# A change to a kernel

A Trainium2 kernel in Tile. Each change is traced through the code before it is run; then its result is given, and at the end why.

## The inputs

From the reference program:

~~~python
D_MODEL = 2048
BATCH = 1
SEQ = 512
DEPTH = 2
EPS = 1e-6
GLA_HEADS = 4
GLA_DK = D_MODEL // 16
GLA_DV = D_MODEL // 8
GLA_LOWRANK = 16
GLA_TAU = 16.0
GLA_CHUNK = 64
FOX_HEADS = 8
FOX_DH = D_MODEL // 16
FOX_W = FOX_HEADS * FOX_DH
FOX_BLOCK = 128
S5_WIDTH = D_MODEL
S5_GROUP_CH = 16
S5_GROUPS = S5_WIDTH // S5_GROUP_CH
S5_STATE = 64
N_EVEN = (DEPTH + 1) // 2
N_ODD = DEPTH // 2
AB_SIZES = (GLA_HEADS * GLA_DK, GLA_HEADS * GLA_DK, GLA_HEADS * GLA_DV, GLA_LOWRANK, GLA_HEADS * GLA_DV,
            FOX_W, FOX_W, FOX_W, FOX_HEADS, FOX_W)
AB_IN = sum(AB_SIZES)
MIX_W = GLA_HEADS * GLA_DV + FOX_W
NORM_EPS = 1e-6
BLOCK = 128
LRU_WIDTH = 1024
LRU_BLOCKS = 8
LRU_BLOCK_DIM = LRU_WIDTH // LRU_BLOCKS
CONV_WIDTH = 4
LRU_C = 8.0
SWA_Q_HEADS = 16
SWA_KV_HEADS = 2
SWA_HEAD_DIM = 64
SWA_GROUP = SWA_Q_HEADS // SWA_KV_HEADS
SWA_WIDTH = SWA_Q_HEADS * SWA_HEAD_DIM
SWA_KV_WIDTH = SWA_KV_HEADS * SWA_HEAD_DIM
WINDOW = 128
EVEN_IN = sum(EVEN_SPLITS)
MLA_V = 128
def setup_inputs(seed=0):
    out = dict(first_inputs(seed))
    for name, value in second_inputs(seed + 1).items():
        if name != "x":
            out[name + "_2"] = value
    return out
def setup_inputs(seed=0):
    import zlib
    import numpy as np
    out = dict(_drawn_inputs(seed))
    spreads = {}
    factors = {'ab_norm_g': 5.398,
     'gla_alpha_b': 8.0,
     'gla_head_g': 8.0,
     'fox_f_b': 4.986,
     'c_norm_g': 8.0,
     's5_lambda_re': 64.0,
     's5_lambda_im': 35.216,
     's5_log_step': 36.8,
     's5_b_re': 49.52,
     's5_b_im': 49.832,
     's5_c_re': 49.848,
     's5_c_im': 49.424,
     'glu_b': 8.0,
     'final_norm_g': 4.814,
     'l0_gate_x_b_2': 24.819,
     'l0_gate_a_b_2': 38.659,
     'l0_sinks_2': 8.0,
     'l1_q_norm_2': 8.0,
     'l1_kv_norm_2': 8.0,
     'l1_lambda_q1_2': 8.0,
     'l1_lambda_q2_2': 3.821,
     'l1_subln_2': 29.61}
    for name, (base, spread) in spreads.items():
        noise = np.random.default_rng([zlib.crc32(name.encode()), seed]).standard_normal(out[name].shape)
        drawn = base * np.exp(spread * noise) if base else spread * noise
        out[name] = __import__('jax').numpy.asarray(drawn.astype(out[name].dtype))
    for name, factor in factors.items():
        out[name] = (out[name] * factor).astype(out[name].dtype)
    return out
~~~

## The kernel

This version passes the check below. Parts that the changes do not touch are left out, as marked.

~~~python
import math
from contextlib import ExitStack, contextmanager
import numpy as np
import concourse.bacc as bacc
import concourse.bass as bass
import concourse.tile as tile
from concourse import mybir
from concourse.bass_utils import run_bass_kernel_spmd
F32 = mybir.dt.float32
F32R = mybir.dt.float32r
BF16 = mybir.dt.bfloat16
I32 = mybir.dt.int32
U8 = mybir.dt.uint8
AF = mybir.ActivationFunctionType
ALU = mybir.AluOpType
AX = mybir.AxisListType
PSUM = bass.MemoryType.PSUM
DRAM = bass.MemoryType.DRAM
P = 128
S = 512
D = 2048
KT = D // P
EPS = 1e-6
NEG = -1e30
LEVELS = (1, 2, 4, 8, 16, 32, 64)
LAMBDA_INIT = 0.8 - 0.6 * math.exp(-0.3)
def shape_constants():
# ... lines 28 to 30 left out
    prev = np.where(i[None, :] <= i[:, None], np.float32(NEG), np.float32(0)).astype(np.float32)
    half = 32
    freq = np.power(np.float32(10000.0), -np.arange(half, dtype=np.float32) / np.float32(half)).astype(np.float32)
    ang = (np.arange(S, dtype=np.float32)[None, :] * freq[:, None]).astype(np.float32)
    cos, sin = np.cos(ang).astype(np.float32), np.sin(ang).astype(np.float32)
# ... lines 36 to 39 left out
    for s in LEVELS:
        q = np.arange(64)
        blk, off = q // s, q % s
        kb, ko = i // (2 * s), i % (2 * s)
        masks.append((kb[:, None] == blk[None, :]) & (ko[:, None] < s))
    lm = np.concatenate(masks + [np.eye(P, dtype=bool)], 1).astype(np.float32)
    return {
# ... lines 47 to 50 left out
COLS = (("ab_g", "ab_norm_g"), ("head_g", "gla_head_g"), ("alpha_b", "gla_alpha_b"), ("c_g", "c_norm_g"),
# ... lines 52 to 54 left out
def layout(inputs):
# ... lines 56 to 58 left out
    for name, key in COLS:
        if key in a:
            v = a.pop(key).reshape(-1, P)
            cols.append(v)
            where[name] = (n, len(v))
            n += len(v)
# ... lines 65 to 72 left out
        bc = np.zeros((16, 2, 64, 896), b.dtype)
# ... lines 74 to 84 left out
class Net:
    def __init__(self, nc, tc, ctx, I, col):
# ... lines 87 to 89 left out
        self.cp = en(tc.tile_pool(name="cp", bufs=1))
        self.sp = en(tc.tile_pool(name="sp", bufs=1))
        self.pp = en(tc.tile_pool(name="pp", bufs=1, space=PSUM))
        self.dp = en(tc.tile_pool(name="dp", bufs=1, space=DRAM))
        self.BUFS = dict(wraw=3, whl=4, ha=8, hb=3, hc=4, vs=4, wk=4, wt=2, ge=2, pt=2, bc=2, tk=4, sm=8, smb=2,
                         rawa=8, rawb=8, hl=16)
        self.PSB = dict(pj=4, sc=2, tr=1, po=1)
        self.dma = nc.sync
        self.setup()
    def name(self, tag):
        self.n += 1
        return f"{tag}{self.n}"
    def t(self, tag, shape, dtype=F32):
        return self.sp.tile(shape, dtype, name=self.name(tag), tag=tag, bufs=self.BUFS.get(tag, 1))
    def wk(self, tag="wk"):
        return self.t(tag, [P, S])
    def ps(self, tag):
        return self.pp.tile([P, S], F32, name=self.name(tag), tag=tag, bufs=self.PSB[tag])
    def hd(self, tag, dtype=F32):
        return self.t(tag, [P, S], dtype)
    def raw(self, kt):
        return self.hd("rawa" if kt < 8 else "rawb")
    def act(self, out, in_, func=AF.Copy, **kw):
        return self.nc.scalar.activation(out, in_, func, **kw)
    def tt(self, out, a, b, op, eng=None):
        return (eng or self.nc.vector).tensor_tensor(out, a, b, op=op)
    def stt(self, out, a, s, b, op0, op1, **kw):
        return self.nc.vector.scalar_tensor_tensor(out, a, s, b, op0=op0, op1=op1, **kw)
    def ts(self, out, a, s1, s2=None, op0=ALU.mult, op1=None, eng=None):
        e = eng or self.nc.vector
        if op1 is None:
            return e.tensor_scalar(out, a, s1, None, op0=op0)
        return e.tensor_scalar(out, a, s1, s2, op0=op0, op1=op1)
    def mm(self, out, l, r, start=True, stop=True):
        return self.nc.tensor.matmul(out, l, r, start=start, stop=stop)
    def tr(self, out, in_):
        k = in_.shape[0]
        return self.nc.tensor.transpose(out, in_, self.ident[:k, :k])
    @contextmanager
    def after(self, instructions):
        with ExitStack() as st:
            for i in instructions:
                st.enter_context(self.tc.issue_after(i.ins))
            yield
    def setup(self):
        nc, I, cp = self.nc, self.I, self.cp
        self.ident = cp.tile([P, P], F32, name="ident")
        self.dma.dma_start(self.ident, I["cf"][:, 0:128])
        stage = self.t("wk", [P, S])
        self.dma.dma_start(stage[:, 0:384], I["cf"][:, 128:512])
        self.identb = cp.tile([P, P], BF16, name="identb")
        nc.vector.tensor_copy(self.identb, self.ident)
        self.maskb = cp.tile([P, 3, P], BF16, name="maskb")
        nc.vector.tensor_copy(self.maskb.rearrange("p a b -> p (a b)"), stage[:, 0:384])
        self.ones = cp.tile([P, 1], F32, name="ones")
        nc.vector.memset(self.ones, 1.0)
        self.onesr = cp.tile([P, P], F32R, name="onesr")
        self.act(self.onesr, self.ones.to_broadcast([P, P]))
        self.mhalf = cp.tile([P, 4], F32, name="mhalf")
        nc.gpsimd.memset(self.mhalf, -0.5)
        n = I["cols"].shape[1]
        self.cols = cp.tile([P, n], F32, name="cols")
        with self.tc.high_priority(offset=2000):
            nc.scalar.dma_start(self.cols, I["cols"])
    def c(self, name, i=0):
        o = self.col[name][0] + i
        return self.cols[:, o:o + 1]
    def cs(self, name):
        o, n = self.col[name]
        return self.cols[:, o:o + n]
    def split(self, dst_hi, dst_lo, src, g=None):
        if g is None:
            self.act(dst_hi, src)
            self.tt(dst_lo, src, dst_hi.bitcast(F32), ALU.subtract)
        else:
            self.act(dst_hi, src, scale=g)
            self.stt(dst_lo, src, g, dst_hi.bitcast(F32), ALU.mult, ALU.subtract)
    def split_all(self, raws, gname=None, perm=False):
        out = []
        for kt, src in enumerate(raws):
            h = self.t("hl", [P, 2, S], F32R)
            hi, lo = h[:, 0], h[:, 1]
            if perm:
                src = src.rearrange("p (n t) -> p t n", t=4)
                hi = hi.rearrange("p (t n) -> p t n", t=4)
                lo = lo.rearrange("p (t n) -> p t n", t=4)
            self.split(hi, lo, src, gname and gname(kt))
            out.append(h)
        return lambda kt, part: out[kt][:, part]
    CW = 256
    def wpiece(self, src, k0, n, ncol):
        shape = [2, self.CW] if ncol <= self.CW else [1, ncol]
        with self.tc.high_priority(offset=600):
            raw = self.t("wraw", [P] + shape)
            src(k0, n, raw)
            whl = self.t("whl", [P, 2] + shape, F32R)
            self.split(whl[:, 0, 0:n, 0:ncol], whl[:, 1, 0:n, 0:ncol], raw[:, 0:n, 0:ncol])
        return whl
    def wcols(self, w, *segs):
        def src(k0, n, dst):
            o = 0
            for c0, wd in segs:
                self.dma.dma_start(dst[:, 0:n, o:o + wd],
                                   w[k0 * P:(k0 + n) * P, c0:c0 + wd].rearrange("(k p) f -> p k f", p=P))
                o += wd
        return src
    PARTS = ((0, 0), (0, 1), (1, 0))
    def chunkF(self, h, nk, src, ncol, evac):
        nf = ncol // P
        pts = [self.ps("pj") for _ in range(nf)]
        for k0 in range(0, nk, 2):
            n = min(2, nk - k0)
            whl = self.wpiece(src, k0, n, ncol)
            for f in range(nf):
                fs = slice(f * P, (f + 1) * P)
                for j in range(n):
                    kt = k0 + j
                    for m, (a, b) in enumerate(self.PARTS):
                        self.mm(pts[f], whl[:, a, j, fs], h(kt, b),
                                start=(kt == 0 and m == 0), stop=(kt == nk - 1 and m == 2))
                if k0 + n == nk:
                    evac(f, pts[f])
    def chunkT(self, h, nk, src, ncol, evac):
        pts = [self.ps("pj") for t in range(4)]
        step = 2 if ncol <= self.CW else 1
        for k0 in range(0, nk, step):
            n = min(step, nk - k0)
            whl = self.wpiece(src, k0, n, ncol)
            for t in range(4):
                tsl = slice(t * P, (t + 1) * P)
                for j in range(n):
                    kt = k0 + j
                    for m, (a, b) in enumerate(self.PARTS):
                        self.mm(pts[t][:, 0:ncol], h(kt, a)[:, tsl], whl[:, b, j, 0:ncol],
                                start=(kt == 0 and m == 0), stop=(kt == nk - 1 and m == 2))
                if k0 + n == nk:
                    evac(t, pts[t][:, 0:ncol])
    def projF(self, h, nk, w, c0, ncol, evac):
        for o in range(0, ncol, self.CW):
            self.chunkF(h, nk, self.wcols(w, (c0 + o, min(self.CW, ncol - o))), min(self.CW, ncol - o),
                        lambda f, ps, o=o: evac(o // P + f, ps))
    def bcast(self, tok, bc=None, tag="tr"):
        parts = self.t("tk", [P, 2, 4], F32R)
        self.split(parts[:, 0], parts[:, 1], tok)
        pb = self.ps(tag)
        for i in range(2):
            dg = self.hd("wt", F32R)
            self.tt(dg.rearrange("p (t m) -> p t m", t=4),
                    self.ident.unsqueeze(1).to_broadcast([P, 4, P]),
                    parts[:, i].bitcast(F32).unsqueeze(2).to_broadcast([P, 4, P]), ALU.mult)
            self.mm(pb, self.onesr, dg, start=(i == 0), stop=(i == 1))
        if bc is None:
            bc = self.t("bc", [P, S])
        self.act(bc, pb)
        return bc
    def colsum(self, accs, perm=False, tag="tr"):
        accs = accs if isinstance(accs, list) else [accs]
        pt = self.ps(tag)
        for t in range(4):
            for i, acc in enumerate(accs):
                av = acc.rearrange("p (n t) -> p t n", t=4) if perm else acc.rearrange("p (t n) -> p t n", t=4)
                self.mm(pt[:, t:t + 1], av[:, t], self.ones, start=(i == 0), stop=(i == len(accs) - 1))
        return pt[:, 0:4]
    def rsqrt(self, ss, dim, mul=None):
        m = self.t("tk", [P, 4])
        if mul is None:
            self.ts(m, ss, 1.0 / dim, EPS, ALU.mult, ALU.add)
        else:
            self.stt(m, ss, 1.0 / dim, mul, ALU.mult, ALU.mult)
            self.ts(m, m, EPS, None, ALU.add)
        r = self.t("tk", [P, 4])
        self.nc.gpsimd.tensor_tensor(r, m, self.mhalf, op=ALU.pow)
        return r
    def sumsq(self, raws):
        acc = self.t("acc", [P, S])
        for kt, r in enumerate(raws):
            self.square_into(acc, r, kt == 0)
        return acc
    def square_into(self, acc, x, first):
        if first:
            self.act(acc, x, AF.Square)
        else:
            q = self.wk("wt")
            self.act(q, x, AF.Square)
            self.tt(acc, acc, q, ALU.add, eng=self.nc.gpsimd)
    def silu2(self, ps, bc, out=None):
        g = self.wk("ge")
        self.tt(g, ps, bc, ALU.mult)
        th = self.wk("ge")
        self.act(th, g, AF.Tanh, scale=0.5)
        out = th if out is None else out
        self.stt(out, th, 1.0, g, ALU.add, ALU.mult)
        return out
    def new_mix(self):
        self.mix, self.first = [None] * KT, {}
    def mixt(self, kt):
        if self.mix[kt] is None:
            self.mix[kt] = self.raw(kt)
        return self.mix[kt]
    def gate(self, kt0, bc):
        def evac(f, ps):
            m = self.mixt(kt0 + f)
            if kt0 + f in self.first:
                s2 = self.silu2(ps, bc)
                self.stt(m, s2, 0.5, m, ALU.mult, ALU.mult)
            else:
                self.first[kt0 + f] = True
                self.silu2(ps, bc, m)
        return evac
    def put(self, kt, o, col=None, row=None):
        m = self.mixt(kt)
        gated = kt in self.first
        self.first[kt] = True
        if col is not None:
            dst = self.wk() if gated else m
            self.stt(dst, o, col, row, ALU.mult, ALU.mult)
            o = dst
        elif not gated:
            self.act(m, o)
        if gated:
            self.stt(m, o, 0.5, m, ALU.mult, ALU.mult)
    def load_x(self, x):
        raws, self.xd = [], []
        for kt in range(KT):
            self.xd.append(x[kt * P:(kt + 1) * P])
            r = self.raw(kt)
            with self.tc.high_priority(offset=540 - 8 * kt):
                self.dma.dma_start(r, self.xd[kt])
            raws.append(r)
        return raws
    def store_x(self, kt, r):
        d = self.dp.tile([P, S], F32, name=self.name("xd"), tag=f"xd{kt}", bufs=2)
        self.dma.dma_start(d, r)
        self.xd[kt] = d
    def w_out(self, h, w, perm=False, fac=None, fold=None, store=True, beside=None):
        raws = []
        accs = [self.t("acc", [P, S])]
        acc2 = self.t("acc2", [P, S]) if fold else None
# ... lines 328 to 355 left out
        return raws, accs, acc2
    def norm(self, acc, perm=False):
        tok = self.rsqrt(self.colsum(acc, perm, "sc"), D)
        return tok, self.bcast(tok, tag="sc")
    def final_out(self, raws, acc, gname, out):
        bc = self.norm(acc)[1]
        for kt, r in enumerate(raws):
            o = self.hd(("ha", "hc")[kt % 2])
            if kt % 3 == 1:
                self.act(r, r, scale=self.c(gname, kt))
                self.tt(o, r, bc, ALU.mult, eng=self.nc.gpsimd)
            else:
                self.stt(o, r, self.c(gname, kt), bc, ALU.mult, ALU.mult)
            (self.nc.sync if kt % 2 else self.nc.scalar).dma_start(out[kt * P:(kt + 1) * P], o)
    def transpose_into(self, pt, t, probs, n, eng):
        pb = self.ps("tr")
        for a in range(n):
            self.tr(pb[:, a * P:(a + 1) * P], probs[:, a * P:(a + 1) * P])
        o = t * (t + 1) // 2 * P
        if eng:
            self.act(pt[:, o:o + n * P], pb[:, 0:n * P])
        else:
            self.nc.vector.tensor_copy(pt[:, o:o + n * P], pb[:, 0:n * P])
    def softmax_tile(self, n, scores, scale, bias=None, rowmul=None):
        w = n * P
        pb = self.ps("sc")
        scores(pb[:, 0:w])
        st = self.t("sm", [P, 4])
        mx, nm, sums, r = [st[:, i:i + 1] for i in range(4)]
        pr = self.wk()
        if bias is None:
            self.nc.vector.tensor_reduce(mx, pb[:, 0:w], axis=AX.X, op=ALU.max)
            self.ts(nm, mx, -scale)
            self.act(pr[:, 0:w], pb[:, 0:w], AF.Exp, scale=scale, bias=nm, accum_out=sums)
        else:
            self.nc.vector.tensor_tensor_reduce(
                out=pr[:, 0:w], in0=pb[:, 0:w], in1=bias[:, 0:w], scale=scale, scalar=-3e38,
                op0=ALU.add, op1=ALU.max, accum_out=mx)
            self.ts(nm, mx, -1.0)
            self.act(pr[:, 0:w], pr[:, 0:w], AF.Exp, bias=nm, accum_out=sums)
        self.nc.vector.reciprocal(r, sums)
        return pr, r
    def causal_scores(self, t, pairs):
        def scores(pb):
            w = pb.shape[1]
            for i, (q, k) in enumerate(pairs):
                self.mm(pb, q[:, t * P:(t + 1) * P], k[:, 0:w], start=(i == 0), stop=False)
            self.mm(pb[:, w - P:w], self.identb, self.maskb[:, 1], start=False, stop=True)
        return scores
    def pv(self, pt, v):
        po = self.ps("po")
        for t in range(4):
            o = t * (t + 1) // 2 * P
            for kt in range(t + 1):
                self.mm(po[:, t * P:(t + 1) * P], v(kt), pt[:, o + kt * P:o + (kt + 1) * P],
                        start=(kt == 0), stop=(kt == t))
        return po
    def layer_ab(self, raws, beside=None):
# ... lines 414 to 416 left out
        tok, bc = self.norm(self.sumsq(raws))
# ... lines 418 to 423 left out
        def ev_q(f, ps):
            gq[f] = self.hd("ha")
            self.stt(gq[f], ps, dh ** -0.5, bc, ALU.mult, ALU.mult)
        def ev_k(f, ps):
            gk[f] = self.hd("ha")
            self.tt(gk[f], ps, bc, ALU.mult)
# ... lines 430 to 437 left out
        fb = self.cp.tile([40, 1], F32, name="fb")
# ... lines 439 to 441 left out
        def ev_v(slab):
            def e(t, ps):
                self.act(slab[:, t], ps[:, 0:256], scale=tok[:, t:t + 1])
            return e
        def gla_v(hh):
            gv[hh] = self.t("vs", [P, 4, 256])
            self.chunkT(h, KT, self.wcols(w, (ov + 256 * hh, 256)), 256, ev_v(gv[hh]))
# ... lines 449 to 452 left out
        def ev_n(t, ps):
            for a, b, n in ((0, 256, 16), (32, 272, 8)):
                self.ts(sn[:, t, a:a + n], ps[:, b:b + n], tok[:, t:t + 1])
            self.tr(pn[0:40, t * P:(t + 1) * P], sn[:, t])
            ev_v(gv[0])(t, ps)
# ... lines 458 to 463 left out
        for hh in range(4):
# ... lines 465 to 476 left out
        order.append(self.act(zf[zr], zf[zr], AF.Exp, scale=-1.0))
# ... lines 478 to 480 left out
        for hh in range(4):
# ... lines 482 to 486 left out
        cd = self.dp.tile([8, S], F32, name="cdecay")
        self.dma.dma_start(cd, zf[zr])
        B = lmt[:, 144:176].rearrange("p (h c) -> p h c", h=4)
        for hh in range(4):
            nc.vector.tensor_copy(B[:, hh], gb[hh][:, 63::64])
        OF = lmt[:, 176:272].rearrange("p (l h c) -> p l h c", l=3, h=4)
# ... lines 493 to 506 left out
        def gla_scores(hh):
            q, k, b = gq[hh], gk[hh], gb[hh]
            at = self.t("pt", [P, 1280])
            AD = at[:, 0:512]
# ... lines 511 to 572 left out
            ats[hh] = at
        def gla_out(hh):
            at = ats[hh]
            AD, A1, A2 = at[:, 0:512], at[:, 512:768], at[:, 768:1280]
# ... lines 577 to 598 left out
        def fox_in(g2):
            q, k = [None] * 2, [None] * 2
            def mk(lst):
                def e(f, ps):
                    lst[f] = self.hd("ha")
                    self.tt(lst[f], ps, bc, ALU.mult)
                return e
            self.projF(h, KT, w, fq + g2 * 256, 256, mk(q))
            self.projF(h, KT, w, fk + g2 * 256, 256, mk(k))
            v = self.t("vs", [P, 4, 256])
            self.chunkT(h, KT, self.wcols(w, (fv + g2 * 256, 256)), 256, ev_v(v))
            foxes[g2] = q, k, v
# ... lines 611 to 624 left out
        def gates(kt0, n):
            self.projF(h, KT, w, (og + kt0 * P) if kt0 < 8 else (fg + (kt0 - 8) * P), n * P, self.gate(kt0, bc))
        beside = beside or (lambda i: None)
        def gla_q(i):
            self.projF(h, KT, w, oq + 256 * i, 256, lambda f, ps: ev_q(2 * i + f, ps))
            self.projF(h, KT, w, ok + 256 * i, 256, lambda f, ps: ev_k(2 * i + f, ps))
# ... lines 631 to 659 left out
    def s5_params(self):
        nc, I, A = self.nc, self.I, ALU
        H = 64
        slab = self.t("vs", [P, 16, H])
        used = [0]
        def T(n):
            used[0] += 1
            return slab[:, used[0] - 1]
# ... lines 668 to 678 left out
        self.tt(a, lr, st, A.mult, eng=g)
        self.tt(th, li, st, A.mult, eng=g)
# ... lines 681 to 697 left out
        self.tt(s2, s2, s2, A.mult, eng=g)
        self.ts(s2, s2, 2.0, eng=g)
# ... lines 700 to 706 left out
        self.ts(t, em, 1.0, None, A.add, eng=g)
        self.ts(k, a, -1.0, None, A.is_ge, eng=g)
        nc.vector.copy_predicated(mag, k.bitcast(I32), t)
        M = self.t("vs", [P, 13, H])
        N = [M[:, i] for i in range(13)]
        L = lambda m, part: N[2 * (m - 1) + part]
        x, y = T("x"), T("y")
        self.tt(L(1, 0), mag, co, A.mult, eng=g)
        self.tt(L(1, 1), mag, si, A.mult, eng=g)
        def cmul(dr, di, ar, ai, br, bi):
            self.tt(x, ar, br, A.mult, eng=g)
            self.tt(y, ai, bi, A.mult, eng=g)
            self.tt(dr, x, y, A.subtract, eng=g)
            self.tt(x, ar, bi, A.mult, eng=g)
            self.tt(y, ai, br, A.mult, eng=g)
            self.tt(di, x, y, A.add, eng=g)
# ... lines 723 to 726 left out
        self.tt(nr, em, co, A.mult, eng=g)
        self.tt(nr, nr, s2, A.subtract, eng=g)
        ni = L(1, 1)
        self.tt(x, lr, lr, A.mult, eng=g)
        self.tt(y, li, li, A.mult, eng=g)
        self.tt(den, x, y, A.add, eng=g)
        nc.vector.reciprocal(den, den)
        self.tt(x, nr, lr, A.mult, eng=g)
        self.tt(y, ni, li, A.mult, eng=g)
        self.tt(x, x, y, A.add, eng=g)
        self.tt(N[8], x, den, A.mult, eng=g)
        self.tt(x, ni, lr, A.mult, eng=g)
        self.tt(y, nr, li, A.mult, eng=g)
        self.tt(x, x, y, A.subtract, eng=g)
        self.tt(N[9], x, den, A.mult, eng=g)
        W = self.t("hc", [P, 2, 3, H])
        for s_ in range(3):
            cmul(W[:, 0, s_], W[:, 1, s_], N[8], N[9], L(3 - s_, 0), L(3 - s_, 1))
        self.wtab = self.dp.tile([16, 2, 4, 2, 4, 64], F32, name="s5w")
        for half in range(2):
# ... lines 747 to 759 left out
        self.tt(x, mag, mag, A.mult, eng=g)
        self.tt(N[10], x, x, A.mult, eng=g)
# ... lines 762 to 798 left out
        tb = self.dp.tile([16, P, 236], F32, name="s5tab")
# ... lines 800 to 810 left out
    def s5_batch_params(self, b):
        nc, I, A = self.nc, self.I, ALU
        g = nc.gpsimd
        M = self.t("smb", [P, 40])
        self.dma.dma_start(M, self.s5tab[b][:, 196:236])
        X1 = self.t("vs", [P, 1024])
        Y = self.t("vs", [P, 1024])
        u0, u1, X3 = Y[:, 512:768], Y[:, 768:1024], X1[:, 896:1008]
        BP = X1[:, 0:256].rearrange("p (i q c) -> p i q c", i=2, q=4)
        CP = X1[:, 256:384].rearrange("p (i q c) -> p i q c", i=2, q=4)
        BT = X1[:, 384:896].rearrange("p (i f) -> p i f", i=2)
        WT = Y[:, 0:512].rearrange("p (i f) -> p i f", i=2)
# ... lines 823 to 826 left out
        d = [self.dp.tile(sh, F32, name=self.name("s5d")) for sh in ([P, 2, 256], [P, 2, S], [4, P, 64])]
        self.s5d.append(d)
        Z = self.t("wt", [P, S])
# ... lines 830 to 841 left out
        GG = self.t("ha", [P, 2, 256])
# ... lines 843 to 852 left out
        BB = self.t("ha", [P, 4, 4, 32])
# ... lines 854 to 870 left out
    def s5_batch(self, b, U, dbc, z):
# ... lines 872 to 876 left out
        H = (slice(0, 64), slice(64, 128))
# ... lines 878 to 894 left out
        self.tt(v4(u[0]), av(0), bv(0), A.mult, eng=g)
        self.tt(v4(u[1]), av(1), bv(1), A.mult, eng=g)
        self.tt(C, u[0], u[1], A.subtract, eng=g)
        self.tt(v4(u[0]), av(0), bv(1), A.mult, eng=g)
        self.tt(v4(u[1]), av(1), bv(0), A.mult, eng=g)
        self.tt(Sn, u[0], u[1], A.add, eng=g)
# ... lines 901 to 904 left out
        UT = self.t("fac" if b % 2 else "acc", [P, S])
# ... lines 906 to 923 left out
        v3 = lambda ap: ap.rearrange("p (q n) -> p q n", q=4)
        lo = lambda ap: v3(ap)[:, :, 0:P - 1]
        hi = lambda ap: v3(ap)[:, :, 1:P]
        xs, b1 = [self.wk("wt"), self.wk("wt")], self.t("acc2", [P, S])
        for x in xs:
            g.memset(v3(x)[:, :, 0:1], 0.0)
        self.tt(hi(xs[0]), lo(a1), lo(C), A.mult)
        self.tt(lo(b1), lo(a3), lo(Sn), A.mult)
        self.tt(hi(xs[1])[H[0]], hi(xs[0])[H[1]], lo(b1)[H[1]], A.subtract, eng=g)
        self.tt(hi(xs[0])[H[0]], hi(xs[0])[H[0]], lo(b1)[H[0]], A.subtract, eng=g)
        self.tt(lo(a1), lo(a1), lo(Sn), A.mult)
        self.tt(lo(a3), lo(a3), lo(C), A.mult)
        for i in range(2):
            self.tt(hi(xs[i])[H[1]], lo(a1)[H[i]], lo(a3)[H[i]], A.add, eng=g)
        py = self.ps("po")
        for q in range(4):
            self.mm(py[:, pq(q)], UT[:, pq(q)], M0[:, q].rearrange("p g f -> p (g f)"), stop=False)
            for i in range(2):
                self.mm(py[:, q * P + 64 * i:q * P + 64 * i + 64], xs[i][:, pq(q)],
                        G[:, i * 256 + q * 64:i * 256 + q * 64 + 64], start=False, stop=(i == 1))
        du = a1
        v8 = lambda ap: ap.rearrange("p (h t c) -> p h t c", h=8, t=4)
# ... lines 946 to 958 left out
    def layer_c(self, raws, acc):
        nc, I = self.nc, self.I
        w = I["c_w_in"][0]
        tok, bc = self.norm(acc, perm=True)
        h = self.split_all(raws, lambda k: self.c("c_g", k), perm=True)
        zr = [None] * KT
        gd = [self.dp.tile([P, S], F32, name=f"gated{i}") for i in range(KT)]
        running = []
        def advance(new=None):
            if new is not None:
                next(new)
                running.append(new)
            if len(running) > (new is not None):
                next(running.pop(0), None)
        def states(c_):
            us = self.t("vs", [P, 2, S])
            uv = us.rearrange("p b (h t c) -> p (b h) t c", h=8, t=4)
            def ev_u(t, ps):
                self.act(uv[:, :, t], ps.rearrange("p (h c) -> p h c", c=16), scale=tok[:, t:t + 1])
            self.chunkT(h, KT, self.wcols(w, (c_ * 256, 256)), 256, ev_u)
            dbc = self.t("cst", [P, 256])
            self.dma.dma_start(dbc, I["s5_d"][0:1, c_ * 256:(c_ + 1) * 256].to_broadcast([P, 256]))
            for b in range(2):
                kt = 2 * c_ + b
                zr[kt] = self.raw(kt)
                advance(self.s5_batch(kt, us[:, b], dbc[:, b * P:(b + 1) * P], zr[kt]))
        def gates(c_):
            def ev_g(f, ps):
                s2 = self.silu2(ps, bc)
                self.dma.dma_start(gd[2 * c_ + f], s2)
            self.projF(h, KT, w, D + c_ * 256, 256, ev_g)
        states(0)
        states(1)
# ... lines 992 to 997 left out
        h = self.split_all(zr)
        hb = self.t("smb", [P, 16])
        self.ts(hb, self.cs("glu_b"), 0.5)
        def ev_z(kt, ps):
            sg = self.wk()
            self.dma.dma_start(sg, gd[kt])
            th = self.wk("ge")
            self.act(th, ps, AF.Tanh, scale=0.5, bias=hb[:, kt:kt + 1])
            z = zr[kt]
            self.stt(th, th, 1.0, z, ALU.add, ALU.mult)
            self.stt(z, th, 0.25, sg, ALU.mult, ALU.mult)
        self.projF(h, KT, I["glu_w"][0], 0, D, ev_z)
        return self.split_all(zr)
    def layer_even(self, raws, tok, bc):
# ... lines 1012 to 1014 left out
        consts = self.t("smb", [P, 48])
        hb, kap, sink = consts[:, 0:16], consts[:, 16:32], consts[:, 32:48]
        self.ts(hb[:, 0:8], self.cs("gx_b"), 0.5)
        self.ts(hb[:, 8:16], self.cs("ga_b"), 0.5)
        lam = self.cs("lam")
        self.act(kap[:, 0:8], lam, AF.Abs)
# ... lines 1021 to 1027 left out
        lru = {}
        def lru_in(gi):
            gwt = self.hd(("cst", "lm")[gi % 2])
            gw = [gwt[:, 0:256], gwt[:, 256:512]]
            for i, nm in enumerate(("l0_gate_x_w_2", "l0_gate_a_w_2")):
                self.dma.dma_start(gw[i].rearrange("p (n e) -> p n e", n=2), I[nm][2 * gi:2 * gi + 2].rearrange("n d e -> d n e"))
            cs = []
            def ev_x(f, ps):
                kt = 2 * gi + f
                x = self.wk("ge")
                self.tt(x, ps, bc, ALU.mult)
                c_ = self.hd("hc")
                cw = lambda j: self.c("conv_w", 8 * j + kt)
                self.ts(c_, x, cw(3), self.c("conv_b", kt), ALU.mult, ALU.add)
                for lag in (1, 2, 3):
                    self.stt(c_[:, lag:], x[:, 0:S - lag], cw(3 - lag), c_[:, lag:], ALU.mult, ALU.add)
                cs.append(c_)
            self.projF(h, KT, w, gi * 256, 256, ev_x)
            lru[gi] = gw, cs
        def lru_group(gi):
            gw, cs = lru[gi]
            slab = self.t("vs", [P, 2, S])
            aa = []
            for f, c_ in enumerate(cs):
                kt = 2 * gi + f
                pi, pa = self.ps("pj"), self.ps("pj")
                self.mm(pi, gw[0][:, f * P:(f + 1) * P], c_)
                self.mm(pa, gw[1][:, f * P:(f + 1) * P], c_)
                ti, ta = self.wk("wt"), self.wk("wt")
                self.act(ti, pi, AF.Tanh, scale=0.5, bias=hb[:, kt:kt + 1])
                self.act(ta, pa, AF.Tanh, scale=0.5, bias=hb[:, 8 + kt:9 + kt])
                self.stt(c_, ti, 1.0, c_, ALU.add, ALU.mult)
                a = self.hd("hc")
                self.act(a, ta, AF.Exp, scale=kap[:, kt:kt + 1], bias=kap[:, kt:kt + 1])
                self.act(ti, ta, AF.Tanh, scale=kap[:, 8 + kt:9 + kt], bias=kap[:, 8 + kt:9 + kt])
                self.act(ta, a, AF.Square)
                self.stt(slab[:, f], ta, 1.0, ti, ALU.add, ALU.mult)
                aa.append(a)
            self.act(slab, slab, AF.Sqrt)
            for f in range(2):
                self.stt(cs[f], cs[f], 0.5, slab[:, f], ALU.mult, ALU.mult)
                m = self.mixt(2 * gi + f)
                self.first[2 * gi + f] = True
                nc.vector.tensor_tensor_scan(m, aa[f], cs[f], 0.0, op0=ALU.mult, op1=ALU.add)
        kd = [self.hd("hb"), self.hd("hb")]
        vt = self.hd("hb")
        def ev_kv(f, ps):
            if f == 0:
                for kv in range(2):
                    for half in range(2):
                        ks, hs = slice(64 * kv, 64 * kv + 64), slice(64 * half, 64 * half + 64)
                        self.tt(kd[kv][hs], ps[ks], bc[ks], ALU.mult)
            else:
                vf = self.wk("wt")
                self.tt(vf, ps, bc, ALU.mult)
                pt = self.ps("tr")
                for t in range(4):
                    self.tr(pt[:, t * P:(t + 1) * P], vf[:, t * P:(t + 1) * P])
                self.act(vt, pt)
        self.projF(h, KT, w, 3072, 256, ev_kv)
        nc.scalar.dma_start(sink, I["l0_sinks_2"].rearrange("(a b) -> a b", a=1).to_broadcast([P, 16]))
        scale = 64 ** -0.5
        mb = self.maskb.rearrange("p a b -> p (a b)")
        def pair(j, q):
            kv = j // 4
            po = self.ps("po")
            for tp in range(2):
                pT2 = self.t("pt", [P, 2, S])
                pTs = [pT2[:, 0], pT2[:, 1]]
                for hf in range(2):
                    hs = slice(64 * hf, 64 * hf + 64)
                    sk = sink[:, 2 * j + hf:2 * j + hf + 1]
                    pb = self.ps("sc")
                    for a in range(2):
                        t = 2 * tp + a
                        o = a * 256
                        if t:
                            self.mm(pb[:, o:o + 256], self.identb, mb[:, 0:256], stop=False)
                            self.mm(pb[:, o:o + 256], q[hs, t * P:(t + 1) * P], kd[kv][hs, (t - 1) * P:(t + 1) * P], start=False)
                        else:
                            self.mm(pb[:, 0:P], self.identb, mb[:, 256:384])
                            self.mm(pb[:, P:256], self.identb, mb[:, 128:256], stop=False)
                            self.mm(pb[:, P:256], q[hs, 0:P], kd[kv][hs, 0:P], start=False)
                    p3 = pb.rearrange("p (a b) -> p a b", a=2)
                    st = self.t("sm", [P, 8])
                    mx, nm, sm, es = [st[:, 2 * i:2 * i + 2] for i in range(4)]
                    nc.vector.tensor_reduce(mx, p3, axis=AX.X, op=ALU.max)
                    self.ts(mx, mx, scale, sk, ALU.mult, ALU.max)
                    self.ts(nm, mx, -1.0)
                    pr = self.wk()
                    r3 = pr.rearrange("p (a b) -> p a b", a=2)
                    for a in range(2):
                        self.act(r3[:, a], p3[:, a], AF.Exp, scale=scale, bias=nm[:, a:a + 1], accum_out=sm[:, a:a + 1])
                    self.act(es, nm, AF.Exp, bias=sk)
                    self.tt(sm, sm, es, ALU.add)
                    nc.vector.reciprocal(sm, sm)
                    for a in range(2):
                        self.ts(r3[:, a], r3[:, a], sm[:, a:a + 1])
                    first = 0 if tp else 1
                    pt = self.ps("tr")
                    for a in range(first, 4):
                        self.tr(pt[:, a * P:(a + 1) * P], pr[:, a * P:(a + 1) * P])
                    pT = pTs[hf]
                    self.act(pT[:, first * P:S], pt[:, first * P:S])
                for a in range(2):
                    t = 2 * tp + a
                    kts = [(t - 1, 2 * a), (t, 2 * a + 1)] if t else [(0, 1)]
                    for i, (kt, blk) in enumerate(kts):
                        for hf in range(2):
                            self.mm(po[64 * hf:64 * hf + 64, t * P:(t + 1) * P], vt[:, kt * P + 64 * kv:kt * P + 64 * kv + 64],
                                    pTs[hf][:, blk * P:(blk + 1) * P], start=(i == 0), stop=(i == len(kts) - 1))
            self.put(8 + j, po)
        q = [None] * 8
        def ev_q(f, ps):
            q[f] = self.hd("ha")
            self.tt(q[f], ps, bc, ALU.mult)
        def q_in(gi):
            self.projF(h, KT, w, 2048 + gi * 256, 256, lambda f, ps: ev_q(2 * gi + f, ps))
        def gates(i):
            self.projF(h, KT, w, 1024 + i * 256, 256, self.gate(2 * i, bc))
            self.projF(h, KT, w, 3328 + i * 256, 256, self.gate(8 + 2 * i, bc))
        q_in(0)
        for gi in range(4):
            lru_in(gi)
            for j in range(2):
                pair(2 * gi + j, q[2 * gi + j])
            if gi < 3:
                q_in(gi + 1)
            else:
                gates(0)
            lru_group(gi)
        for i in range(1, 4):
            gates(i)
        return self.split_all(self.mix)
    def layer_odd(self, raws, tok, bc):
        nc, I = self.nc, self.I
        w = I["l1_w_in_2"]
        h = self.split_all(raws, lambda k: self.c("norms", 16 + k))
        lv = self.wk("wt")
        for i, nm in enumerate(("q1", "k1", "q2", "k2")):
            nc.scalar.dma_start(lv[:, i * 64:(i + 1) * 64],
                                I[f"l1_lambda_{nm}_2"].rearrange("(a b) -> a b", a=1).to_broadcast([P, 64]))
# ... lines 1170 to 1174 left out
        self.act(lt[:, 0:2], lt[:, 0:2], AF.Exp)
        self.tt(lt[:, 2:3], lt[:, 1:2], lt[:, 0:1], ALU.subtract)
        self.ts(lt[:, 2:3], lt[:, 2:3], -LAMBDA_INIT, None, ALU.add)
        nlam = lt[:, 2:3]
# ... lines 1179 to 1181 left out
        for i in range(2):
            nc.scalar.dma_start(rope[i], I["rope"][:, i])
        def rotate(x):
            sw = self.wk("wt")
            for i in range(4):
                o = (i ^ 1) * 32
                self.act(sw[i * 32:i * 32 + 32], x[o:o + 32])
            self.tt(sw, sw, rope[1], ALU.mult, eng=nc.gpsimd)
            self.tt(x, x, rope[0], ALU.mult)
            self.tt(x, x, sw, ALU.add)
        part2 = lambda tag: (self.hd(tag, F32R), self.hd(tag, F32R))
        ckv = [part2("rawb") for _ in range(4)]
        cq = [part2("rawa") for _ in range(2)]
        tl = [self.t("vs", [P, 2, S], F32R) for _ in range(2)]
        cq += [(x[:, 0], x[:, 1]) for x in tl]
        cq += [part2("hc") for _ in range(2)]
        def latent(dst, acc_, f, ps, gname):
            x = self.wk()
            self.tt(x, ps, bc, ALU.mult)
            self.square_into(acc_, x, f == 0)
            self.split(dst[f][0], dst[f][1], x, self.c(gname, f))
        acc_kv = self.hd("hb")
        self.projF(h, KT, w, 768, 512, lambda f, ps: latent(ckv, acc_kv, f, ps, "kv_norm"))
        kv_tok = self.rsqrt(self.colsum(acc_kv), 512)
        kv_bc = self.bcast(kv_tok, self.t("acc2", [P, S]))
        acc_q = self.hd("hb")
        self.projF(h, KT, w, 0, 768, lambda f, ps: latent(cq, acc_q, f, ps, "q_norm"))
        kr = self.hd("hb")
        def ev_kr(f, ps):
            self.tt(kr, ps, bc, ALU.mult)
            rotate(kr)
        self.chunkF(h, KT, self.wcols(w, (1280, 64), (1280, 64)), P, ev_kr)
        q_tok = self.rsqrt(self.colsum(acc_q), 768)
        q_bc = self.bcast(q_tok, self.t("fac", [P, S]))
        hkv = lambda kt, part: ckv[kt][part]
        hq = lambda kt, part: cq[kt][part]
        self.new_mix()
        def into(lst, fac, tag="ha"):
            def e(f, ps):
                lst[f] = self.hd(tag)
                self.tt(lst[f], ps, fac, ALU.mult)
            return e
        def into_v(v, fac):
            def e(t, ps):
                self.act(v[:, t], ps, scale=fac[:, t:t + 1])
            return e
        wk_, wq_ = I["l1_w_ukv_2"], I["l1_w_uq_2"]
        def mla_group(gi):
            hs = range(2 * gi, 2 * gi + 2)
            kn, qn, qr = [None] * 2, [None] * 2, [None]
            self.chunkF(hkv, 4, self.wcols(wk_, *[(256 * i, P) for i in hs]), 256, into(kn, kv_bc))
            v = self.t("vs", [P, 4, 256])
            self.chunkT(hkv, 4, self.wcols(wk_, *[(256 * i + P, P) for i in hs]), 256, into_v(v, kv_tok))
            self.chunkF(hq, 6, self.wcols(wq_, *[(192 * i, P) for i in hs]), 256, into(qn, q_bc))
            self.chunkF(hq, 6, self.wcols(wq_, *[(192 * i + P, 64) for i in hs]), P, into(qr, q_bc, "hb"))
            rotate(qr[0])
            for f in range(2):
                half = slice(64 * f, 64 * f + 64)
                pt = self.t("pt", [P, 1280])
                for t in range(4):
                    pr, r = self.softmax_tile(
                        t + 1, self.causal_scores(t, [(qn[f], kn[f]), (qr[0][half], kr[half])]), 192 ** -0.5)
                    wd = (t + 1) * P
                    self.ts(pr[:, 0:wd], pr[:, 0:wd], r)
                    self.transpose_into(pt, t, pr, t + 1, t % 2)
                po = self.pv(pt, lambda kt: v[:, kt, f * P:(f + 1) * P])
                self.put(2 * gi + f, po)
        def diff_group(gi):
            q, k = [None] * 2, [None] * 2
            self.projF(h, KT, w, 2368 + gi * 256, 256, into(q, bc))
            self.projF(h, KT, w, 3392 + gi * 256, 256, into(k, bc))
            v = self.t("vs", [P, 4, 256])
            self.chunkT(h, KT, self.wcols(w, (4416 + gi * 256, 256)), 256, into_v(v, tok))
            for f in range(2):
                pt = self.t("pt", [P, 1280])
                for t in range(4):
                    wd = (t + 1) * P
                    both = []
                    for comp in range(2):
                        cs_ = slice(64 * comp, 64 * comp + 64)
                        both.append(self.softmax_tile(t + 1, self.causal_scores(t, [(q[f][cs_], k[f][cs_])]), 64 ** -0.5))
                    (p0, r0), (p1, r1) = both
                    self.tt(r1, r1, nlam, ALU.mult)
                    self.ts(p1[:, 0:wd], p1[:, 0:wd], r1)
                    self.stt(p0[:, 0:wd], p0[:, 0:wd], r0, p1[:, 0:wd], ALU.mult, ALU.add)
                    self.transpose_into(pt, t, p0, t + 1, t % 2)
                po = self.pv(pt, lambda kt: v[:, kt, f * P:(f + 1) * P])
                sq = self.wk("wt")
                self.act(sq, po, AF.Square)
                rb = self.bcast(self.rsqrt(self.colsum(sq), P))
                self.put(8 + 2 * gi + f, po, sub, rb)
        def gates(kt0, n):
            self.projF(h, KT, w, (1344 + kt0 * P) if kt0 < 8 else (5440 + (kt0 - 8) * P), n * P, self.gate(kt0, bc))
        gates(0, 2)
        mla_group(0)
        gates(2, 2)
        for i in range(1, 4):
            mla_group(i)
        for i in range(4):
            diff_group(i)
            if i < 2:
                gates(4 + 2 * i, 2)
        gates(8, 8)
        return self.split_all(self.mix)
def emit(nc, tc, I, col, out, layers=("ab", "c", "even", "odd")):
    with ExitStack() as ctx:
        net = Net(nc, tc, ctx, I, col)
        raws = net.load_x(I["x"])
        tok = bc = fac = acc2 = None
        second = "even" in layers or "odd" in layers
        last = layers[-1]
        end = lambda name: dict(store=False) if name == last else {}
        def params(o):
            if o == 0:
                net.s5_params()
            else:
                for b in range(16 * (o - 1) // 11, min(16, 16 * o // 11)):
                    net.s5_batch_params(b)
        if "ab" in layers:
            h = net.layer_ab(raws, beside=params if "c" in layers else None)
            raws, acc, _ = net.w_out(h, I["ab_w_out"][0], beside=params if "c" in layers else None, **end("ab"))
        else:
            acc = net.sumsq(raws)
        if "c" in layers:
            if "ab" not in layers:
                net.s5_params()
                for b in range(16):
                    net.s5_batch_params(b)
            h = net.layer_c(raws, acc)
            raws, acc, acc2 = net.w_out(h, I["c_w_out"][0], perm=True, fold="fin_g" if second else None, **end("c"))
        if second:
            if acc2 is not None:
                t1 = net.rsqrt(net.colsum(acc), D)
                fac = net.bcast(t1, net.t("fac", [P, S]))
                sq = net.t("tk", [P, 4])
                net.tt(sq, t1, t1, ALU.mult)
                tok = net.rsqrt(net.colsum(acc2), D, mul=sq)
                net.tt(tok, tok, t1, ALU.mult)
                bc = net.bcast(tok)
            else:
                tok, bc = net.norm(acc)
            if "even" in layers:
                h = net.layer_even(raws, tok, bc)
                raws, acc, _ = net.w_out(h, I["l0_w_out_2"], fac=fac, **end("even"))
                fac = None
                tok, bc = net.norm(acc) if "odd" in layers else (None, None)
            if "odd" in layers:
                h = net.layer_odd(raws, tok, bc)
                raws, acc, _ = net.w_out(h, I["l1_w_out_2"], fac=fac, **end("odd"))
        net.final_out(raws, acc, "fin2" if second else "fin_g", out)
def kernel(**inputs):
    nc = bacc.Bacc("TRN2", target_bir_lowering=False, num_devices=1)
    arrays, col = layout(inputs)
    arrays = {f"in_{k}_dram": v for k, v in arrays.items()}
    I = {k[3:-5]: nc.dram_tensor(k, v.shape, mybir.dt.from_np(v.dtype), kind="ExternalInput").ap() for k, v in arrays.items()}
    out = nc.dram_tensor("out_0_dram", (D, S), F32, kind="ExternalOutput").ap()
    with tile.TileContext(nc, schedule_with_timeline_sim=True) as tc:
        emit(nc, tc, I, col, out)
    r = run_bass_kernel_spmd(nc, [arrays], core_ids=[0])
    return np.ascontiguousarray(np.asarray(r.results[0]["out_0_dram"]).T)[None]
~~~

## The check

Each version is built for the chip and then run in the instruction-level simulator with its race detector on. The run must end, and the outputs must be finite and agree with the reference within bounds. A version can fail by a data race, a semaphore race, a deadlock, NaN or inf, wrong values, a read of memory that it has not written, or a refusal by the build. The simulator fills memory that was never written with NaN and refuses most reads of bytes that still belong to an earlier tile. Tile gives a tile its slot at its first write; tiles of one tag take their slots in the order in which the code first writes them, while other ready work may be reordered; a deadlock over slots is found when the kernel is built.

## Change 1, to the kernel above

~~~diff
--- before.py
+++ after.py
@@ -164,6 +164,23 @@
         else:
             self.act(dst_hi, src, scale=g)
             self.stt(dst_lo, src, g, dst_hi.bitcast(F32), ALU.mult, ALU.subtract)
+    HALF = (slice(0, 64), slice(64, 128))
+    def stack_q(self, x, tags):
+        out = [self.hd(tag, F32R) for tag in tags]
+        for i, h in enumerate(self.HALF):
+            self.act(out[i][h], x[h])
+            self.tt(out[i][self.HALF[1 - i]], x[h], out[i][h].bitcast(F32), ALU.subtract, eng=self.nc.gpsimd)
+        return out
+    def stack_k(self, x, tags):
+        out = [self.hd(tag, F32R) for tag in tags]
+        for i, h in enumerate(self.HALF):
+            for h2 in self.HALF:
+                self.act(out[i][h2], x[h])
+            self.tt(out[2][h], x[h], out[i][h].bitcast(F32), ALU.subtract, eng=self.nc.gpsimd)
+        return out
+    def stacked(self, i, q, k, lo):
+        h = self.HALF[i]
+        return [(q, k), (q[h], lo[h])]
     def split_all(self, raws, gname=None, perm=False):
         out = []
         for kt, src in enumerate(raws):
@@ -1069,14 +1086,19 @@
                 m = self.mixt(2 * gi + f)
                 self.first[2 * gi + f] = True
                 nc.vector.tensor_tensor_scan(m, aa[f], cs[f], 0.0, op0=ALU.mult, op1=ALU.add)
-        kd = [self.hd("hb"), self.hd("hb")]
+        kd = [self.hd("hb", F32R), self.hd("hb", F32R)]
+        kl = [self.hd("acc", F32R), self.hd("acc2", F32R)]
         vt = self.hd("hb")
         def ev_kv(f, ps):
             if f == 0:
+                x = self.wk("wt")
+                self.tt(x, ps, bc, ALU.mult)
                 for kv in range(2):
-                    for half in range(2):
-                        ks, hs = slice(64 * kv, 64 * kv + 64), slice(64 * half, 64 * half + 64)
-                        self.tt(kd[kv][hs], ps[ks], bc[ks], ALU.mult)
+                    ks = self.HALF[kv]
+                    for hs in self.HALF:
+                        self.act(kd[kv][hs], x[ks])
+                    for hs in self.HALF:
+                        self.tt(kl[kv][hs], x[ks], kd[kv][ks].bitcast(F32), ALU.subtract, eng=nc.gpsimd)
             else:
                 vf = self.wk("wt")
                 self.tt(vf, ps, bc, ALU.mult)
@@ -1095,7 +1117,6 @@
                 pT2 = self.t("pt", [P, 2, S])
                 pTs = [pT2[:, 0], pT2[:, 1]]
                 for hf in range(2):
-                    hs = slice(64 * hf, 64 * hf + 64)
                     sk = sink[:, 2 * j + hf:2 * j + hf + 1]
                     pb = self.ps("sc")
                     for a in range(2):
@@ -1103,11 +1124,13 @@
                         o = a * 256
                         if t:
                             self.mm(pb[:, o:o + 256], self.identb, mb[:, 0:256], stop=False)
-                            self.mm(pb[:, o:o + 256], q[hs, t * P:(t + 1) * P], kd[kv][hs, (t - 1) * P:(t + 1) * P], start=False)
+                            for i, (l, r) in enumerate(self.stacked(hf, q[hf], kd[kv], kl[kv])):
+                                self.mm(pb[:, o:o + 256], l[:, t * P:(t + 1) * P], r[:, (t - 1) * P:(t + 1) * P], start=False, stop=(i == 1))
                         else:
                             self.mm(pb[:, 0:P], self.identb, mb[:, 256:384])
                             self.mm(pb[:, P:256], self.identb, mb[:, 128:256], stop=False)
-                            self.mm(pb[:, P:256], q[hs, 0:P], kd[kv][hs, 0:P], start=False)
+                            for i, (l, r) in enumerate(self.stacked(hf, q[hf], kd[kv], kl[kv])):
+                                self.mm(pb[:, P:256], l[:, 0:P], r[:, 0:P], start=False, stop=(i == 1))
                     p3 = pb.rearrange("p (a b) -> p a b", a=2)
                     st = self.t("sm", [P, 8])
                     mx, nm, sm, es = [st[:, 2 * i:2 * i + 2] for i in range(4)]
@@ -1139,8 +1162,9 @@
             self.put(8 + j, po)
         q = [None] * 8
         def ev_q(f, ps):
-            q[f] = self.hd("ha")
-            self.tt(q[f], ps, bc, ALU.mult)
+            x = self.wk()
+            self.tt(x, ps, bc, ALU.mult)
+            q[f] = self.stack_q(x, ("ha", "ha"))
         def q_in(gi):
             self.projF(h, KT, w, 2048 + gi * 256, 256, lambda f, ps: ev_q(2 * gi + f, ps))
         def gates(i):
@@ -1206,10 +1230,12 @@
         kv_bc = self.bcast(kv_tok, self.t("acc2", [P, S]))
         acc_q = self.hd("hb")
         self.projF(h, KT, w, 0, 768, lambda f, ps: latent(cq, acc_q, f, ps, "q_norm"))
-        kr = self.hd("hb")
+        kr, krl = self.hd("hb", F32R), self.hd("acc", F32R)
         def ev_kr(f, ps):
-            self.tt(kr, ps, bc, ALU.mult)
-            rotate(kr)
+            x = self.wk()
+            self.tt(x, ps, bc, ALU.mult)
+            rotate(x)
+            self.split(kr, krl, x)
         self.chunkF(h, KT, self.wcols(w, (1280, 64), (1280, 64)), P, ev_kr)
         q_tok = self.rsqrt(self.colsum(acc_q), 768)
         q_bc = self.bcast(q_tok, self.t("fac", [P, S]))
@@ -1228,28 +1254,38 @@
         wk_, wq_ = I["l1_w_ukv_2"], I["l1_w_uq_2"]
         def mla_group(gi):
             hs = range(2 * gi, 2 * gi + 2)
-            kn, qn, qr = [None] * 2, [None] * 2, [None]
+            kn, qn, qr = [None] * 2, [None] * 2, []
+            def ev_qr(f, ps):
+                x = self.wk()
+                self.tt(x, ps, q_bc, ALU.mult)
+                rotate(x)
+                qr.extend(self.stack_q(x, ("hb", "hb")))
             self.chunkF(hkv, 4, self.wcols(wk_, *[(256 * i, P) for i in hs]), 256, into(kn, kv_bc))
             v = self.t("vs", [P, 4, 256])
             self.chunkT(hkv, 4, self.wcols(wk_, *[(256 * i + P, P) for i in hs]), 256, into_v(v, kv_tok))
             self.chunkF(hq, 6, self.wcols(wq_, *[(192 * i, P) for i in hs]), 256, into(qn, q_bc))
-            self.chunkF(hq, 6, self.wcols(wq_, *[(192 * i + P, 64) for i in hs]), P, into(qr, q_bc, "hb"))
-            rotate(qr[0])
+            self.chunkF(hq, 6, self.wcols(wq_, *[(192 * i + P, 64) for i in hs]), P, ev_qr)
             for f in range(2):
-                half = slice(64 * f, 64 * f + 64)
                 pt = self.t("pt", [P, 1280])
                 for t in range(4):
                     pr, r = self.softmax_tile(
-                        t + 1, self.causal_scores(t, [(qn[f], kn[f]), (qr[0][half], kr[half])]), 192 ** -0.5)
+                        t + 1, self.causal_scores(t, [(qn[f], kn[f])] + self.stacked(f, qr[f], kr, krl)), 192 ** -0.5)
                     wd = (t + 1) * P
                     self.ts(pr[:, 0:wd], pr[:, 0:wd], r)
                     self.transpose_into(pt, t, pr, t + 1, t % 2)
                 po = self.pv(pt, lambda kt: v[:, kt, f * P:(f + 1) * P])
                 self.put(2 * gi + f, po)
         def diff_group(gi):
-            q, k = [None] * 2, [None] * 2
-            self.projF(h, KT, w, 2368 + gi * 256, 256, into(q, bc))
-            self.projF(h, KT, w, 3392 + gi * 256, 256, into(k, bc))
+            qk = [None] * 4
+            def ev_qk(i):
+                def e(f, ps):
+                    x = self.wk()
+                    self.tt(x, ps, bc, ALU.mult)
+                    qk[2 * i + f] = (self.stack_k(x, ("ha", "ha", "hc")) if f else self.stack_q(x, ("ha", "ha")))
+                return e
+            for i in range(2):
+                hh = 2 * gi + i
+                self.chunkF(h, KT, self.wcols(w, (2368 + hh * P, P), (3392 + hh * P, P)), 256, ev_qk(i))
             v = self.t("vs", [P, 4, 256])
             self.chunkT(h, KT, self.wcols(w, (4416 + gi * 256, 256)), 256, into_v(v, tok))
             for f in range(2):
@@ -1258,8 +1294,9 @@
                     wd = (t + 1) * P
                     both = []
                     for comp in range(2):
-                        cs_ = slice(64 * comp, 64 * comp + 64)
-                        both.append(self.softmax_tile(t + 1, self.causal_scores(t, [(q[f][cs_], k[f][cs_])]), 64 ** -0.5))
+                        q, k = qk[2 * f], qk[2 * f + 1]
+                        both.append(self.softmax_tile(
+                            t + 1, self.causal_scores(t, self.stacked(comp, q[comp], k[comp], k[2])), 64 ** -0.5))
                     (p0, r0), (p1, r1) = both
                     self.tt(r1, r1, nlam, ALU.mult)
                     self.ts(p1[:, 0:wd], p1[:, 0:wd], r1)
~~~

### Trace

1. The hunks in order:
 - `HALF`, `stack_q`, `stack_k` and `stacked` are new. They write F32R tiles by halves, with ACT copies and GpSimd subtracts.
 - layer_even keys: `kd` (tag hb) becomes F32R, `kl` is added in tags acc and acc2, and `x` in tag wt is staged.
 - `pair`: `hs` goes, and each score matmul becomes two, into the same sc columns.
 - layer_even `ev_q`: `x` in wk, two ha tiles for each q.
 - layer_odd: `kr` becomes F32R in hb, `krl` is added in acc, and rotation is done on a wk tile.
 - `mla_group`: `qr` becomes two hb tiles.
 - `diff_group`: one chunkF per head yields q and k; stacks take four ha and one hc per head.

2. Is the arithmetic of a stack right? For i=0, `out[0][0:64]` is the rounded q and `out[0][64:128]` is `x[0:64]` minus it. For i=1, rows 64:128 hold the rounded q and rows 0:64 the remainder. `stack_k` puts the rounded k of half i into both halves of `out[i]`, and the remainder of each half into `out[2][h]`. The K=128 matmul `(q, k)` gives hi·hi + lo·hi in either order of halves. `(q[h], lo[h])` adds hi·lo, because `q[h]` is the rounded half in both cases. Only lo·lo is dropped, the same three terms that `PARTS` keeps.

3. Are all bytes written before a read? In `stack_q` each tile gets both halves. In `stack_k`, `out[i]` gets both from the inner loop, and `out[2]` gets half 0 at i=0 and half 1 at i=1. The subtract reads `out[i][h]` after the ACT copy, and Tile supplies that wait. For kv=1 in `ev_kv`, `kd[1]` is filled in both halves from `x[64:128]`, and the subtract then reads `kd[1][64:128]`, which holds the rounded value. `kl[1]` gets both halves. Nothing is unwritten.

4. Are the new operands legal? The GpSimd subtracts have all operands in SBUF: PSUM is first moved to `x` by VectorE. Both inputs start at the same partition, while the output may start 64 away; `s5_batch` makes this move, with `hi(xs[1])[H[0]]` written from `H[1]` inputs by GpSimd. The result reaches TensorE through a semaphore, which answers the Trainium skill's warning (GPSIMD Engine Reference) that consecutive Pool instructions do not order the eight cores. ACT's shift by 64 resembles `rotate`, which shifts by 32. Writers of every F32R tile declare F32R output. The Trainium skill does not say whether GpSimd may round to float32r, nor whether a 64-row float32r matmul at partition 64 has a limit of its own; output starts at partition 0 with M=128. A small doubt remains here.

5. Do the score groups still accumulate properly? In `pair` with t=1: the mask matmul has start, stop=False; i=0 runs start=False, stop=False; i=1 runs stop=True. For t=0, columns 0:128 get the complete mask, then 128:256 get mask plus two. Each group closes before the next `first_mm` in that bank. In `causal_scores` with three pairs the start is at i=0 only, over all w columns, and the mask closes the last 128. For t=3, w=512, exactly one bank. bf16 mask products mixed with float32r ones all land as fp32.

6. Could two row tiles collide in a bank? One sc tile sees only one half `h`, along with K=128 matmuls that span every row. The other half belongs to the next `ps("sc")`, another bank or a later tenant. This closes.

7. Is there a slot cycle over ha? In layer_even, each `q_in` takes 4 tiles against 8 slots: `q_in(0)` fills 4, `q_in(1)` 4 more, and `q_in(2)` needs those of `q_in(0)`, last read by `pair(0)` and `pair(1)`, which stand earlier in the code. In `diff_group` one group takes 2·(2+2)=8, all the slots. Group 1's first tile waits for group 0's f=0 scores; these need sc, wk, tr, pt and po; of these group 1's projection, which holds pj, takes only wk. The `x` tiles of group 1 come after every `pr` of group 0 in wk order. No cycle.

8. And hb, with three slots? Layer_even: `kd` twice and `vt`, exactly three. Layer_odd: `acc_kv`, `acc_q`, `kr` in that order of first write. `kr` stays. Group 0's two `qr` tiles take the slots of `acc_kv` and `acc_q`, whose last reads are the `colsum` calls for `kv_tok` and `q_tok`, both before `mla_group(0)`. Group 1's pair waits for group 0's scores, earlier in the code. The last group ends the same way.

9. Does hc collide? The four hc slots hold `cq` for kt 4 and 5 until `mla_group(3)`. `diff_group` takes two per group, after it; the fourth `mla_group` precedes the first `diff_group`, so they free up. Gates between them use h, not `cq`.

10. Do acc and acc2 hold something live? In layer_even the earlier acc and acc2 were read by `colsum(acc)` and `colsum(acc2)` in `emit`, before the call; `w_out` later takes acc after the pairs. In layer_odd, acc was read by `net.norm(acc)`; `acc2` is `kv_bc`, untouched by `krl`. The lines that place `rope` and `sub` are left out, so a clash there cannot be judged. Shapes are [P, S] at 4 bytes, so no slot grows.

11. Are indices and names sound? `diff_group`'s chunkF has segments q then k, 128 each, so f=0 is q and f=1 is k; head `2*gi+i` lands in `qk[2*i]` and `qk[2*i+1]`, read as `qk[2 * f]`. Offset 2368+7·128=3264 is the last q head, short of 3392. In `pair`, `q[hf]` is from the list for j, heads 2j and 2j+1, with `kd[j//4]`. `kr` carries its 64 columns twice, so both halves equal the key, as the K=128 product requires. `qr.extend` runs once, since ncol=128 gives one f. The reuse of `i` in `pair` is harmless, as a later loop rebinds it.

12. Weighing: no certain fault was found. The riskiest new access is group 0's `qr` pair in hb, closed by `q_tok = self.rsqrt(self.colsum(acc_q), 768)` standing before `mla_group(0)`. What remains open is whether GpSimd may round to float32r, float32r legality at 64 rows and the unseen `rope` tags. The forecast is a pass.

Verdict before the run: it passes the check (chance of passing: 80 in 100).

### Result

The version passed the check.

## Why change 1 passed

A near version read memory that it had not written, or went out of bounds:

~~~text
RuntimeError: Attempt to read data for sbuf tensor hb2605_16686 (id: 2143) accessed memory that's potentially conflicting with
  - hb2016_13275 (line 103, 
~~~

From that version to this one:

~~~diff
--- before.py
+++ after.py
@@ -1095,7 +1095,8 @@
                 self.tt(x, ps, bc, ALU.mult)
                 for kv in range(2):
+                    ks = self.HALF[kv]
                     for hs in self.HALF:
-                        ks = self.HALF[kv]
                         self.act(kd[kv][hs], x[ks])
+                    for hs in self.HALF:
                         self.tt(kl[kv][hs], x[ks], kd[kv][ks].bitcast(F32), ALU.subtract, eng=nc.gpsimd)
             else:
~~~

The near version broke in `ev_kv`. The rounded keys go into `kd[kv]` one half at a time, and the subtract for `kl` reads only the half that matches the head: `kd[kv][ks].bitcast(F32)`, with `ks = self.HALF[kv]`. For `kv = 1` that is partitions 64 to 127, which the `hs` loop writes second. The passing version runs `self.act(kd[kv][hs], x[ks])` for both halves first and starts the subtracts in a second `for hs in self.HALF:` loop, so the source half is always written.

The near version kept both statements in one loop. With `kv = 0` the half read, 0 to 63, is the one just written. With `kv = 1` and the first `hs`, only 0 to 63 of `kd[1]` is written while 64 to 127 is read. `kd[1]` has tag `hb`, whose three slots were used before, so those bytes still belong to an earlier tile. The message says this: reading `hb2605_16686` touches memory in conflict with `hb2016_13275`. Which `kd` tile that name is, it does not say; in the lines that differ, only `kd[1]` is read before the half is written.

The rule comes from the check: most reads of bytes that still belong to an earlier tile are refused. Tile can order a read only after a write that the code has already issued.

The trace in hindsight. The forecast was right. Step 3 decided it: for `kv=1` it states that `kd[1]` is filled in both halves and that "the subtract then reads `kd[1][64:128]`", which is what the near version lacked. The counts hold: four `ha` tiles per `q_in` and eight per `diff_group`, three `hb` slots, four `hc` slots, offset 3264 for the last head. Step 4 left float32r output from GpSimd and the 64-row matmul open; the build and simulator accepted both, while a chip run is not run. Step 10 left open the lines that place `rope` and `sub`; the pass shows no clash in the simulator.

To carry over. When a change fills a tile by halves and derives another tile from it in the same loop, run each outer trip by hand and check that the half being read was written by an earlier statement, particularly when the half read depends on the outer index and the half written on the inner one.
